# A change to a kernel

A Trainium2 kernel in raw Bass. Each change is traced through the code before it is run; then its result is given, and at the end why.

## The inputs

From the reference program:

~~~python
D_MODEL = 1024
BATCH = 1
SEQ = 256
DEPTH = 1
N_META = 16
HEAD_DIM = 64
SWA_Q_HEADS = D_MODEL // (2 * HEAD_DIM)
SWA_KV_HEADS = max(SWA_Q_HEADS // 4, 1)
SWA_GROUP = SWA_Q_HEADS // SWA_KV_HEADS
FOX_HEADS = D_MODEL // (2 * HEAD_DIM)
SWA_Q_W = SWA_Q_HEADS * HEAD_DIM
SWA_KV_W = SWA_KV_HEADS * HEAD_DIM
FOX_W = FOX_HEADS * HEAD_DIM
D_MIX = SWA_Q_W + FOX_W
OFF_QA = SWA_Q_W
OFF_KA = OFF_QA + SWA_KV_W
OFF_VA = OFF_KA + SWA_KV_W
OFF_QB = OFF_VA + FOX_W
OFF_KB = OFF_QB + FOX_W
OFF_VB = OFF_KB + FOX_W
D_PROJ = OFF_VB + FOX_HEADS
WINDOW = 128
BLOCK = 128
N_BUCKETS = 32
MAX_DISTANCE = 128
D_FF = -(-8 * D_MODEL // (3 * 256)) * 256
EPS = 1e-6
NEG_INF = -1e30
ROPE_THETA = 10000.0
NEG_INF_2 = -1e30
SWA_HEADS = 8
SWA_KV_HEADS_2 = 2
SWA_GROUP_2 = SWA_HEADS // SWA_KV_HEADS_2
SWA_HEAD_DIM = 64
SWA_WINDOW = 128
SWA_BLOCK = 128
MLA_HEADS = 8
MLA_Q_RANK = 256
MLA_KV_RANK = 128
MLA_NOPE_DIM = 64
MLA_ROPE_DIM = 32
MLA_V_DIM = 64
MLA_Q_BLOCK = 128
N_MOD = 6
def setup_inputs(seed=0):
    out = dict(first_inputs(seed))
    for name, value in second_inputs(seed + 1).items():
        if name != "x":
            out[name + "_2"] = value
    return out
def setup_inputs(seed=0):
    import zlib
    import numpy as np
    out = dict(_drawn_inputs(seed))
    spreads = {}
    factors = {'sinks': 8.0,
     'b_ada_2': 4.651,
     'swa_sink_2': 8.0,
     'mla_q_norm_2': 8.0,
     'mla_kv_norm_2': 8.0,
     'out_norm_swa_2': 102.644,
     'out_norm_mla_2': 106.204,
     'final_norm_2': 20.724,
     'w_peer_query_2': 5.998,
     'peer_sub_keys_2': 6.145,
     'peer_expert_u_2': 6.957,
     'peer_expert_v_2': 6.133}
    for name, (base, spread) in spreads.items():
        noise = np.random.default_rng([zlib.crc32(name.encode()), seed]).standard_normal(out[name].shape)
        drawn = base * np.exp(spread * noise) if base else spread * noise
        out[name] = __import__('jax').numpy.asarray(drawn.astype(out[name].dtype))
    for name, factor in factors.items():
        out[name] = (out[name] * factor).astype(out[name].dtype)
    return out
~~~

## The kernel

This version passes the check below. Parts that the changes do not touch are left out, as marked.

~~~python
from contextlib import ExitStack
import numpy as np
import concourse.bass as bass
from concourse import mybir
F32 = mybir.dt.float32
F32R = mybir.dt.float32r
BF16 = mybir.dt.bfloat16
U32 = mybir.dt.uint32
ALU = mybir.AluOpType
ACT = mybir.ActivationFunctionType
AX_X = mybir.AxisListType.X
P = 128
D = 1024
DC = D // P
SEQ = 256
META = 16
N1 = SEQ + META
N2 = SEQ
HEADS = 8
# ... lines 20 to 28 left out
NOPE = 64
ROPE = 32
QK = NOPE + ROPE
QR_C = 2
# ... lines 33 to 35 left out
TILE_COLS = [(0, P), (P, P), (2 * P, META)]
RING = 8
HIGHS = 4
LEAD = 3
ADA_FIRST = 24
N_QK1, N_V1, N_OUT, N_QK2, N_V2, N_QUERY, N_SUB = 13, 5, DC, 9, 1, 16, 2
N_FFN, N_DOWN, N_ADA = 2 * FC, FC, 6 * DC
# ... lines 43 to 46 left out
T_DOWN = T_FFN + N_FFN
T_QK2 = T_DOWN + N_DOWN
T_V2 = T_QK2 + N_QK2
T_OUT2 = T_V2 + N_V2
# ... lines 51 to 71 left out
VEC = {}
# ... lines 73 to 86 left out
CONST = {}
# ... lines 88 to 102 left out
def shape_constants():
    out = np.zeros((P, N_CONST), np.float32)
    def put(name, a):
        at, n = CONST[name]
# ... lines 107 to 113 left out
    for dim in (64, 32):
        half = dim // 2
# ... lines 116 to 119 left out
        rot = np.zeros((P, P), np.float32)
# ... lines 121 to 132 left out
    both = np.concatenate([k + P, k], 1)
# ... lines 134 to 141 left out
    for at, n, d0, u0 in (BIAS_OWN, BIAS_PREV, BIAS_META1, BIAS_META0, BIAS_MM):
# ... lines 143 to 145 left out
        if (at, n, d0, u0) in (BIAS_OWN, BIAS_PREV):
# ... lines 147 to 152 left out
def build(nc, x_t, weights, w_ada, cond_row, up_experts, down_experts, small, vectors, w_f, b_f, rel, const, scratch, out):
    ctx = ExitStack()
    with ctx:
        base = -(-nc.sbuf_base // 32) * 32
        top = [0]
        def put(name, shape, at=None, dt=F32):
            cols = int(np.prod(shape[1:]))
            if at is None:
                at = top[0]
# ... lines 162 to 167 left out
        x_high = put("x_high", [P, DC, N1], dt=F32R)
        x_low = put("x_low", [P, DC, N1], dt=F32R)
        resid = put("resid", [P, DC, N1])
        vec = put("vec", [P, N_VEC])
        modv = put("modv", [P, 6 * DC])
        eps = put("eps", [P, 1])
# ... lines 174 to 176 left out
        ones = put("ones", [P, P])
# ... lines 178 to 187 left out
        def cst(name, rows=P):
            at, n = CONST[name]
            return consts[0:rows, at - 2 * P:at - 2 * P + n]
        squares_at = top[0]
        squares = put("squares", [P, DC, N1])
        cond = put("cond", [P, D], top[0] - D)
        rstds = [put(f"rstd{i}", [P, N1]) for i in range(2)]
# ... lines 195 to 202 left out
        lin_out = put("lin_out", [P, DC, N1])
        ffn_at = top[0]
        qk = put("qk", [P, N_QK1, N1])
        k_mla = qk[:, 0:HEADS, 0:N2]
# ... lines 207 to 211 left out
        rope_tmp2 = put("rope_tmp2", [P, DC, N2], score_at)
# ... lines 213 to 222 left out
        normed = put("normed", [P, DC, N1], bias_at)
        rope_q = put("rope_q", [P, 5, N2], bias_at + DC * N1)
        q_mla = put("q_mla", [P, HEADS, N2], bias_at + DC * N1 + 5 * N2)
# ... lines 226 to 243 left out
        hot1 = [put(f"hot1_{at}", [P, 2, GROUP, HALF], at, BF16) for at in (last_keys, late1)]
        gated1 = [put(f"gated1_{at}", [P, 2, 3, GROUP, HALF], at + GROUP * HALF, BF16) for at in (last_keys, late1)]
        hot2 = [put(f"hot2_{at}", [P, 2, GROUP, KEYS], at, BF16) for at in (last_keys + 4 * GROUP * HALF, late2)]
        zeros = put("zeros", [P, 512], late2 + GROUP * KEYS)
        assert GROUP * (4 * HALF + KEYS) <= RING * N2 and 4 * GROUP * HALF <= 4 * N1 and GROUP * KEYS + 512 <= 4 * N1
        psum = ctx.enter_context(nc.psum_tensor("psum", [P, 8, 512], F32))
        bank = [psum[:, b, :] for b in range(8)]
        flat = psum[:, :, :].rearrange("p b n -> p (b n)")
        names = """
            first_landed consts_landed small_landed ones_set bias_summed bias_vec_set bias_vec_stored
            bias_tables_landed bias_flipped bias_taken squared norm_summed rstd_set normed_set
            high_set low_set pool_low_set tile_used x_high_set x_low_set proj_evacuated
            forget_done forget_set forget_exp cum_set cum_turned cum_q_set cum_spread fox_tables_set
# ... lines 257 to 263 stand in the diff
        """.split()
        s = {n: ctx.enter_context(nc.semaphore(n)) for n in names}
        x_landed = [ctx.enter_context(nc.semaphore(f"x_landed{i}")) for i in range(4)]
        landed = [ctx.enter_context(nc.semaphore(f"landed{i}")) for i in range(RING)]
        ada_landed = [ctx.enter_context(nc.semaphore(f"ada_landed{i}")) for i in range(2)]
        cond_landed = ctx.enter_context(nc.semaphore("cond_landed"))
        def vcol(name, j=0):
            at, n = VEC[name]
            assert j < n
            return vec[:, at + j:at + j + 1]
        R_F, R_QK1, R_V1 = 0, 1, 1 + N_QK1
        R_OUT1 = R_V1 + N_V1
        R_DOWN = R_OUT1 + DC
        R_QK2 = R_DOWN + DC
        R_V2 = R_QK2 + N_QK2
        R_OUT2 = R_V2 + N_V2
        R_QUERY = R_OUT2 + DC
# ... lines 281 to 283 left out
        def shape_of(u):
            kind, _, qt = units[u]
            q0, nq = TILE_COLS[qt]
# ... lines 287 to 289 left out
        def key_blocks(u):
# ... lines 291 to 294 left out
            return [(t, TILE_COLS[t][0] - k0, TILE_COLS[t][1]) for t in range(first, last)]
        flips = []
        for src, dst, rows in ((fox1, bias1, P), (fox0, bias0, P), (foxm, biasm, META)):
            src, dst = (a.rearrange("p h k -> p (h k)") for a in (src, dst))
            for c in range(0, src.shape[1], 512):
                n = min(512, src.shape[1] - c)
                flips.append((src[0:rows, c:c + n], dst[0:rows, c:c + n], rows, n))
# ... lines 302 to 305 left out
        def _(sp):
# ... lines 307 to 320 left out
            for q in range(4):
                sp.wait_ge(s["final_set"], q + 1)
                sp.dma_start(out[:, 2 * q:2 * q + 2, :], lin_out[:, 2 * q:2 * q + 2, 0:N2]).then_inc(s["out_stored"], 16)
            sp.wait_ge(s["out_stored"], 4 * 16)
        @block.gpsimd
        def _(pool):
            nc.gpsimd.memset(ones[:, :], 1.0).then_inc(s["ones_set"], 1)
            nc.gpsimd.memset(eps[:, :], EPS).then_inc(s["ones_set"], 1)
            pool.wait_ge(s["norm_summed"], 1)
# ... lines 330 to 335 left out
            def rows(section, nq, nk):
                at, _, _, u0 = section
# ... lines 338 to 356 left out
            def pool_low(t, i=0):
                n = split_of(t)
                pool.wait_ge(s["high_set"], i * RING + n + 1)
                nc.gpsimd.tensor_tensor(ring_low[:, t % RING, :], ring[:, t % RING, :], w_high[:, n % HIGHS, :].bitcast(F32),
                                        ALU.subtract).then_inc(s["pool_low_set"], 1)
# ... lines 362 to 364 left out
            def gate_rows(n, g, b, place):
# ... lines 366 to 368 left out
                nc.gpsimd.tensor_tensor(gated1[place][:, b], hot1[place][:, b].unsqueeze(1).broadcast_to(shape), gates,
                                        ALU.mult).then_inc(s["hot1_gated"], 1)
# ... lines 371 to 397 left out
            nc.gpsimd.memset(ones[:, :], 1.0).then_inc(s["ones_restored"], 1)
        @block.scalar
        def _(act):
            steps = [0]
            def step(ins):
                steps[0] += 1
                ins.then_inc(s["scalar_step"], 1)
            def settle():
                act.wait_ge(s["scalar_step"], steps[0])
            act.dma_start(vec[:, :], vectors).then_inc(s["first_landed"], 16)
            act.dma_start(w_f_sb, w_f).then_inc(s["first_landed"], 16)
            act.dma_start(bf_sb[0:HEADS, :], b_f).then_inc(s["first_landed"], 16)
            act.dma_start(rel_sb[0:BUCKETS, :], rel).then_inc(s["first_landed"], 16)
            act.dma_start(consts[0:BUCKETS, FEW_ROWS - 2 * P:], const[0:BUCKETS, FEW_ROWS:]).then_inc(s["first_landed"], 16)
            def square(src, at, n):
                chunks = src.shape[1]
# ... lines 414 to 422 stand in the diff
                norms[0] += len(sizes)
            def high(t):
                n = split_of(t)
                act.wait_ge(landed[t % RING], 16 * (t // RING + 1))
                if n >= HIGHS:
                    act.wait_ge(s["tile_used"], tile_of(n - HIGHS) + 1)
                nc.scalar.activation(w_high[:, n % HIGHS, :], ring[:, t % RING, :], ACT.Copy).then_inc(s["high_set"], 1)
# ... lines 430 to 435 left out
            def x_high_pair(src, q, n):
                c = slice(2 * q, 2 * q + 2)
                nc.scalar.activation(x_high[:, c, 0:n], src[:, c, 0:n], ACT.Copy).then_inc(s["x_high_set"], 1)
            def x_highs(src, n, first_normed):
                for q in range(4):
                    if first_normed is not None:
                        act.wait_ge(s["normed_set"], first_normed + q + 1)
                    x_high_pair(src, q, n)
            def evacuate(r, t, dst, src, scale=1.0, more=()):
                high_to(min(t + 1 + LEAD, T_SUB))
                act.wait_ge(s["tile_used"], t + 1)
                ins = nc.scalar.activation(dst, src, ACT.Copy, scale=scale)
                for d, f in more:
                    ins = nc.scalar.activation(d, f, ACT.Copy)
                ins.then_inc(s["proj_evacuated"], 1)
            act.wait_ge(s["ones_set"], 2)
            for q in range(4):
                act.wait_ge(x_landed[q], 16)
                square(resid[:, 2 * q:2 * q + 2, :], 2 * q, N1)
            high_to(LEAD)
            factors(N1, DC)
            x_highs(normed1, N1, 0)
            act.wait_ge(s["forget_done"], 1)
            nc.scalar.activation(f_work[0:HEADS, 0, :], bank[R_F % 4][0:HEADS, 0:N1], ACT.Copy).then_inc(s["proj_evacuated"], 1)
            act.wait_ge(s["forget_set"], 1)
            step(nc.scalar.activation(f_work[0:HEADS, 1, :], f_work[0:HEADS, 0, :], ACT.Abs))
            settle()
            step(nc.scalar.activation(f_work[0:HEADS, 2, :], f_work[0:HEADS, 1, :], ACT.Exp, scale=-1.0))
            settle()
            nc.scalar.activation(f_work[0:HEADS, 1, :], f_work[0:HEADS, 2, :], ACT.Ln, bias=ones[0:HEADS, 0:1]).then_inc(s["forget_exp"], 1)
# ... lines 466 to 470 left out
            for n, (_, dst, rows, cols) in enumerate(flips):
                act.wait_ge(s["bias_flipped"], n + 1)
                nc.scalar.activation(dst, bank[4 + n % 4][0:rows, 0:cols], ACT.Copy).then_inc(s["bias_taken"], 1)
# ... lines 474 to 478 left out
            def exps(u):
# ... lines 480 to 482 left out
                for h in range(4):
                    ins = nc.scalar.activation(score[u % 3][0:nq, h, 0:n], score[u % 3][0:nq, h, 0:n], ACT.Exp,
                                               bias=stats[u % 2][0:nq, 4 + h:5 + h],
# ... lines 486 to 506 left out
            def take_outputs(r0, last_tile):
                for j in range(DC):
                    evacuate(r0 + j, last_tile(j), lin_out[:, j, :], bank[(r0 + j) % 4][:, 0:N1])
                    if j % 2:
                        act.wait_ge(s["proj_evacuated"], r0 + j + 1)
                        square(lin_out[:, j - 1:j + 1, :], j - 1, N1)
            def resid_squares(n, before):
                for q in range(4):
                    act.wait_ge(s["resid_set"], before + q + 1)
                    square(resid[:, 2 * q:2 * q + 2, 0:n], 2 * q, n)
            act.wait_ge(s["cond_moved"], 1)
            take_outputs(R_OUT1, lambda j: T_OUT1 + j)
            factors(N1, DC)
            resid_squares(N1, 0)
            factors(N1, DC)
            x_highs(normed, N1, 4)
            def loop_high(i, t):
# ... lines 524 to 526 left out
                nc.scalar.activation(w_high[:, n % HIGHS, :], ring[:, t % RING, :], ACT.Copy).then_inc(s["high_set"], 1)
            def silu(j, k):
                act.wait_ge(s["tile_used"], j * 2 + T_FFN + 2)
                nc.scalar.activation(silu_sb[:, k, :], bank[2 * k][:, 0:N1], ACT.Silu).then_inc(s["silu_set"], 1)
            def ffn_highs(j, at, k):
                act.wait_ge(s["ffn_act_set"], j + 1)
                nc.scalar.activation(ffn_high[:, at, :], silu_sb[:, k:k + 1, :], ACT.Copy).then_inc(s["ffn_high_set"], 1)
            def silu_pair(i, k):
# ... lines 535 to 541 left out
                if not (unrolled and j == 0):
                    ffn_highs(j - 1, slice(j - 1, j) if unrolled else bass.ds(j - 1, 1), (k - 1) % 4)
# ... lines 544 to 546 left out
                for k in range(4):
                    silu_pair(i, k)
            for k in range(FC % 4):
                silu_pair(FC // 4, k)
            ffn_highs(FC - 1, slice(FC - 1, FC), (FC - 1) % 4)
            next_high[0] = T_DOWN + LEAD
            take_outputs(R_DOWN, lambda j: T_DOWN + (j * FC + FC - 1) // DC)
# ... lines 554 to 589 stand in the diff
                square(mixed[:, 2 * q:2 * q + 2, 0:N2], 2 * q, N2)
            factors(N2, 4, 4)
            x_highs(normed, N2, 10)
            for j in range(DC):
                high_to(T_OUT2 + j + 1 + LEAD)
                if j % 2:
# ... lines 596 to 602 stand in the diff
            for tt in range(2):
                act.wait_ge(s["keys_scored"] if tt == 0 else s["tile_used"], 1 if tt == 0 else T_UP)
                nc.scalar.activation(keys_s[:, tt], flat[:, tt * 2048:(tt + 1) * 2048].rearrange("p (a n) -> p a n", n=P),
                                     ACT.Copy).then_inc(s["keys_evacuated"], 1)
            def gelu(e, at, k):
                act.wait_ge(s["tile_used"], e + T_UP + 1)
                nc.scalar.activation(acts[:, at, :], bank[4 + k][:, 0:N2].unsqueeze(1), ACT.Gelu).then_inc(s["gelu_set"], 1)
            high_to(T_UP + LEAD)
            for e in range(RING):
                high_to(T_UP + e + 1 + LEAD)
                gelu(e, slice(e, e + 1), e % 4)
# ... lines 614 to 624 left out
            nc.scalar.activation(choice_t, flat[:, 0:6 * P].rearrange("p (k n) -> p k n", k=3), ACT.Copy).then_inc(s["choice_t_set"], 1)
            gelus(HALF // RING, KEYS // RING - 1)
            act.wait_ge(s["gates_done"], GROUPS - RING)
            for k in range(RING):
                loop_high(KEYS // RING - 1, T_UP + k + LEAD)
                e = KEYS - RING + k
                gelu(e, slice(e, e + 1), k % 4)
            def picked_high(at, k):
                nc.scalar.activation(x_high[:, k:k + 1, 0:N2], acts[:, at, :], ACT.Copy).then_inc(s["picked_high_set"], 1)
# ... lines 634 to 639 left out
            for e in range(LEAD):
                picked_high(slice(e, e + 1), e % 4)
            down_operands(0, HALF // RING - 1)
            for e in range(HALF - RING, HALF):
                loop_high(0, T_DOWN_E + e + LEAD)
                if e + LEAD < HALF:
                    picked_high(slice(e + LEAD, e + LEAD + 1), (e + LEAD) % 4)
            act.wait_ge(s["gates_used"], 2 * GROUPS)
            for e in range(HALF, HALF + LEAD):
                picked_high(slice(e, e + 1), e % 4)
            down_operands(HALF // RING, KEYS // RING - 1)
            for e in range(KEYS - RING + LEAD, KEYS):
                loop_high(0, T_DOWN_E + e)
                picked_high(slice(e, e + 1), e % 4)
            resid_squares(N2, 8)
            factors(N2, DC)
        @block.tensor
        def _(pe):
            def wait_low(t, i=0):
                a_round = RING if t < T_UP else lows_until(t + RING) - lows_until(t)
                pe.wait_ge(s["pool_low_set" if by_pool(t) else "low_set"], i * a_round + lows_until(t))
            def tile(t):
                wait_low(t)
                return w_high[:, split_of(t) % HIGHS, :], ring_low[:, t % RING, :]
# ... lines 664 to 674 stand in the diff
                for q in range(4):
                    sum_pair(2 * q, range(DC), n)
            def bank_free(r):
                if r >= 4:
                    pe.wait_ge(s["proj_evacuated"], r - 3)
                return bank[r % 4]
            def layer(b, parts, n, new_input=None):
                high, low = parts
                for c in range(DC):
                    if new_input is not None and c % 2 == 0:
                        pe.wait_ge(s["x_low_set"], 4 * new_input + c // 2 + 1)
                    xh, xl = x_high[:, c, 0:n], x_low[:, c, 0:n]
# ... lines 687 to 692 left out
            def natural(r, t, tiles, src):
                b = bank_free(r)
                pe.wait_ge(landed[t % RING], 16 * (t // RING + 1))
                for q, (q0, nq) in enumerate(tiles):
                    for c in range(DC):
                        ins = nc.tensor.matmul(b[0:nq, q * P:(q + 1) * P], src[:, c, q0:q0 + nq], cut_cols(ring[:, t % RING, :], c),
                                               start=(c == 0), stop=(c == DC - 1))
                ins.then_inc(s["tile_used"], 1)
# ... lines 701 to 703 left out
            hot = cst("bucket", BUCKETS)
            nc.tensor.matmul(bank[4][0:HEADS, 0:512], rel_sb[0:BUCKETS, :], hot[:, 0:512], start=True, stop=True)
            nc.tensor.matmul(bank[5][0:HEADS, 0:N_BIAS - 512], rel_sb[0:BUCKETS, :], hot[:, 512:N_BIAS],
                             start=True, stop=True).then_inc(s["bias_summed"], 1)
            for c in range(DC):
                if c % 2 == 0:
                    pe.wait_ge(s["normed_set"], c // 2 + 1)
                ins = nc.tensor.matmul(bank[0][0:HEADS, 0:N1], w_f_sb[:, c, :], normed1[:, c, :], start=(c == 0), stop=(c == DC - 1))
# ... lines 712 to 716 left out
            for n, (src, _, rows, cols) in enumerate(flips):
                if n >= 4:
                    pe.wait_ge(s["bias_taken"], n - 3)
                nc.tensor.matmul(bank[4 + n % 4][0:rows, 0:cols], cst("flip")[0:rows, P - rows:P], src, start=True, stop=True).then_inc(s["bias_flipped"], 1)
            def spread(h):
# ... lines 722 to 724 left out
                nc.tensor.matmul(bank[5 + h % 2][:, 0:N1], sel[:, h, :], f_work[0:HEADS, 5, :], start=True, stop=True).then_inc(s["cum_spread"], 1)
# ... lines 726 to 738 left out
            def scores(u):
# ... lines 740 to 743 left out
                for h in range(4):
                    c, half = 2 * g + h // 2, h % 2
# ... lines 746 to 765 left out
            def attend(u):
# ... lines 767 to 772 left out
                for h in range(4):
                    c, half = 2 * g + h // 2, h % 2
# ... lines 775 to 789 left out
            pe.wait_ge(s["proj_evacuated"], R_OUT1)
            attention(0, len(units1))
            for j in range(DC):
                linear(R_OUT1 + j, T_OUT1 + j, N1, 1 if j == 0 else None)
                if j in (3, 5, 7):
                    sum_pair(j - 3, range(DC), N1)
            sum_pair(DC - 2, range(DC), N1)
            sum_squares(N1)
            def gate_up(i, k):
                for side in range(2):
# ... lines 800 to 803 left out
                    layer(bank[2 * k + side], (w_high[:, split_of(t) % HIGHS, :], ring_low[:, t % RING, :]), N1,
# ... lines 805 to 813 left out
            for j in range(DC):
# ... lines 815 to 819 left out
                    nc.tensor.matmul(b[:, 0:N1], high, ffn_low[:, f, :], start=False, stop=False)
                    ins = nc.tensor.matmul(b[:, 0:N1], low, ffn_high[:, f, :], start=False, stop=(f == FC - 1))
                    if n % DC == DC - 1:
                        ins.then_inc(s["tile_used"], 1)
                if j in (3, 5, 7):
                    sum_pair(j - 3, range(DC), N1)
            sum_pair(DC - 2, range(DC), N1)
# ... lines 827 to 869 stand in the diff
                    sum_pair(j - 3, range(DC), N2)
            sum_pair(DC - 2, range(DC), N2)
            for j in range(N_QUERY):
                linear(R_QUERY + j, T_QUERY + j, N2, 5 if j == 0 else None)
            pe.wait_ge(s["proj_evacuated"], R_QUERY + N_QUERY)
            for k in range(N_SUB):
                t = T_SUB + k
                pe.wait_ge(landed[t % RING], 16 * (t // RING + 1))
            for tt in range(2):
                for a in range(16):
                    ins = nc.tensor.matmul(flat[:, tt * 2048 + a * P:tt * 2048 + (a + 1) * P], query[:, a, tt * P:(tt + 1) * P],
# ... lines 881 to 886 left out
            def up(i, k, base=0):
# ... lines 888 to 891 left out
                layer(bank[4 + k % 4], (w_high[:, split_of(t) % HIGHS, :], ring_low[:, t % RING, :]), N2)
            def gate_matrices(n, b, place, late=False):
# ... lines 894 to 897 left out
                for q in range(GROUP):
                    for part in range(3):
                        ins = nc.tensor.matmul(bank[(4 if late else 0) + b][:, q * HALF:(q + 1) * HALF], hot2[place][:, b, q, :],
# ... lines 901 to 957 left out
        def _(dve):
            steps = [0]
            def step(ins):
                steps[0] += 1
                ins.then_inc(s["vector_step"], 1)
            def settle():
                dve.wait_ge(s["vector_step"], steps[0])
            def normalise(dst, src, gain, chunks, n, factor=rstd):
                for c in chunks:
                    ins = nc.vector.scalar_tensor_tensor(out=dst[:, c, 0:n], in0=src[:, c, 0:n], scalar=vcol(gain[0], gain[1] + c),
                                                         in1=factor[:, 0:n], op0=ALU.mult, op1=ALU.mult)
                return ins
            next_low = [0]
            def low(t):
                n = split_of(t)
                dve.wait_ge(s["high_set"], n + 1)
                nc.vector.tensor_tensor(ring_low[:, t % RING, :], ring[:, t % RING, :], w_high[:, n % HIGHS, :].bitcast(F32),
                                        ALU.subtract).then_inc(s["low_set"], 1)
            def low_to(t):
                while next_low[0] < t:
                    if not (next_low[0] in WHOLE or by_pool(next_low[0])):
                        low(next_low[0])
                    next_low[0] += 1
            def loop_low(i, t):
# ... lines 982 to 985 left out
                nc.vector.tensor_tensor(ring_low[:, t % RING, :], ring[:, t % RING, :], w_high[:, n % HIGHS, :].bitcast(F32),
                                        ALU.subtract).then_inc(s["low_set"], 1)
            def x_low_pair(k, q, src, n):
                dve.wait_ge(s["x_high_set"], 4 * k + q + 1)
                c = slice(2 * q, 2 * q + 2)
                nc.vector.tensor_tensor(x_low[:, c, 0:n], src[:, c, 0:n], x_high[:, c, 0:n].bitcast(F32), ALU.subtract).then_inc(s["x_low_set"], 1)
# ... lines 992 to 997 stand in the diff
                    if q < 4:
                        chunk_pair(q).then_inc(s["normed_set"], 1)
                    if q:
                        x_low_pair(k, q - 1, dst, n)
            def pair(q):
                return range(2 * q, 2 * q + 2)
            next_ada = [0]
            def modulation(n):
                for j in range(next_ada[0], min(next_ada[0] + n, N_ADA)):
# ... lines 1007 to 1012 left out
                    nc.vector.tensor_tensor_reduce(w, w, conds[j >= ADA_FIRST][:, :], 1.0, 0.0, ALU.mult, ALU.add, modv[:, j:j + 1]).then_inc(s["ada_used"], 1)
                next_ada[0] = min(next_ada[0] + n, N_ADA)
            dve.wait_ge(s["first_landed"], 16 * 5)
            low_to(LEAD)
# ... lines 1017 to 1019 left out
            m = cst("bmask", HEADS)
            nc.vector.tensor_tensor(bias_vec[0:HEADS, 0:512], bank[4][0:HEADS, :], m[:, 0:512], ALU.add).then_inc(s["bias_vec_set"], 1)
            nc.vector.tensor_tensor(bias_vec[0:HEADS, 512:N_BIAS], bank[5][0:HEADS, 0:N_BIAS - 512], m[:, 512:N_BIAS],
                                    ALU.add).then_inc(s["bias_vec_set"], 1)
            dve.wait_ge(s["proj_evacuated"], 1)
            nc.vector.tensor_scalar(f_work[0:HEADS, 0, :], f_work[0:HEADS, 0, :], bf_sb[0:HEADS, 0:1], None, ALU.add).then_inc(s["forget_set"], 1)
            step(nc.vector.memset(f_work[0:HEADS, 4, :], 1.0))
            dve.wait_ge(s["forget_exp"], 1)
            step(nc.vector.scalar_tensor_tensor(out=f_work[0:HEADS, 3, :], in0=f_work[0:HEADS, 0, :], scalar=0.0,
                                                in1=f_work[0:HEADS, 1, :], op0=ALU.min, op1=ALU.subtract))
            settle()
            before = None
            for t in (2, 1, 0):
                c0, n = TILE_COLS[t]
                if before is not None:
                    dve.wait_ge(s["cum_set"], 2 - t)
                nc.vector.tensor_tensor_scan(f_work[0:HEADS, 5, c0:c0 + n], f_work[0:HEADS, 4, c0:c0 + n], f_work[0:HEADS, 3, c0:c0 + n],
                                             0.0 if before is None else before, ALU.mult, ALU.add).then_inc(s["cum_set"], 1)
# ... lines 1038 to 1047 left out
            for h in range(HEADS):
# ... lines 1049 to 1054 left out
                nc.vector.scalar_tensor_tensor(out=foxm[0:META, h, :], in0=b[0:META, 2 * P:N1], scalar=cum_q[0:META, 2, h:h + 1],
                                               in1=cst("causalm", META), op0=ALU.add, op1=ALU.add).then_inc(s["fox_tables_set"], 1)
                if h % 2:
                    modulation(2)
            def add_bias(u):
# ... lines 1060 to 1062 left out
                src = psum[0:nq, 0:4, 0:nk]
# ... lines 1064 to 1066 left out
                if has_sink(u):
                    at = VEC["sinks1" if kind == 0 else "sinks2"][0] + 4 * g
# ... lines 1069 to 1084 left out
                nc.vector.tensor_scalar(st[0:nq, 4:8], st[0:nq, 0:4], -1.0, None, ALU.mult).then_inc(s["max_set"], 1)
            def divide(u):
# ... lines 1087 to 1091 left out
                nc.vector.tensor_tensor(score[u % 3][0:nq, :, 0:nk], score[u % 3][0:nq, :, 0:nk],
                                        st[0:nq, 12:16].unsqueeze(2).broadcast_to([nq, 4, nk]), ALU.mult).then_inc(s["probs_set"], 1)
            def take_mixed(u):
# ... lines 1095 to 1098 left out
                nc.vector.tensor_copy(mixed[:, c:c + 2, q0:q0 + nq],
                                      bank[7][:, 0:2 * P].rearrange("p (c q) -> p c q", q=P)[:, :, 0:nq]).then_inc(s["mixed_set"], 1)
# ... lines 1101 to 1110 left out
            def add_normed(gain):
                for q in range(5):
                    if q < 4:
                        step(normalise(lin_out, lin_out, (gain, 0), pair(q), N1))
                    if q:
                        dve.wait_ge(s["vector_step"], steps[0] - (q < 4))
                        c = slice(2 * q - 2, 2 * q)
                        nc.vector.tensor_tensor(resid[:, c, :], resid[:, c, :], lin_out[:, c, :], ALU.add).then_inc(s["resid_set"], 1)
# ... lines 1119 to 1125 left out
            layer_input(2, lambda q: normalise(normed, resid, ("pre_ffn", 0), pair(q), N1))
            def ffn_lows(j, at, k):
                dve.wait_ge(s["ffn_high_set"], j + 1)
                nc.vector.tensor_tensor(ffn_low[:, at, :], silu_sb[:, k:k + 1, :], ffn_high[:, at, :].bitcast(F32), ALU.subtract).then_inc(s["ffn_low_set"], 1)
            def gate_pair(i, k):
# ... lines 1131 to 1135 left out
                nc.vector.tensor_tensor(silu_sb[:, k, :], silu_sb[:, k, :], bank[2 * k + 1][:, 0:N1], ALU.mult).then_inc(s["ffn_act_set"], 1)
                if not (unrolled and j == 0):
                    ffn_lows(j - 1, slice(j - 1, j) if unrolled else bass.ds(j - 1, 1), (k - 1) % 4)
# ... lines 1139 to 1147 left out
            ffn_lows(FC - 1, slice(FC - 1, FC), (FC - 1) % 4)
            next_low[0] = T_DOWN + LEAD
            while next_low[0] < T_QK2 + LEAD:
                low_to(next_low[0] + 1)
# ... lines 1152 to 1154 left out
            step(nc.vector.tensor_tensor(modv[:, :], modv[:, :], vec[:, b0:b0 + 6 * DC], ALU.add))
            settle()
            for k in (1, 4):
                ins = nc.vector.tensor_scalar(modv[:, k * DC:(k + 1) * DC], modv[:, k * DC:(k + 1) * DC], 1.0, None, ALU.add)
            step(ins)
            dve.wait_ge(s["rstd_set"], 4)
            add_normed("post_ffn")
            def modulate(n, scale_at):
                for c in range(DC):
                    nc.vector.scalar_tensor_tensor(out=normed[:, c, 0:N2], in0=resid[:, c, 0:N2],
                                                   scalar=modv[:, scale_at + c:scale_at + c + 1],
# ... lines 1166 to 1202 stand in the diff
            for j in range(DC):
                r = R_OUT2 + j
                low_to(T_OUT2 + j + 1 + LEAD)
                dve.wait_ge(s["tile_used"], T_OUT2 + j + 1)
                ins = nc.vector.scalar_tensor_tensor(out=resid[:, j, 0:N2], in0=bank[r % 4][:, 0:N2], scalar=modv[:, 2 * DC + j:2 * DC + j + 1],
                                                     in1=resid[:, j, 0:N2], op0=ALU.mult, op1=ALU.add)
# ... lines 1209 to 1215 stand in the diff
            before_gates = T_UP + HALF - RING + LEAD
            def relief(columns):
                since[0] += columns + 60
                if since[0] > PACE and next_low[0] < before_gates:
                    since[0] -= PACE
                    low_to(next_low[0] + 1)
            def top16(src, other, values, where, n):
                for a in range(n):
                    step(nc.vector.max(values[:, a, 0:8], src[:, a, :]))
                    relief(src.shape[2])
                settle()
                for a in range(n):
                    step(nc.vector.max_index(where[:, a, 0:8].bitcast(U32), values[:, a, 0:8], src[:, a, :]))
                    relief(src.shape[2])
                for a in range(n):
                    step(nc.vector.match_replace(other[:, a, :], values[:, a, 0:8], src[:, a, :], LOWEST))
                    relief(src.shape[2])
                settle()
                for a in range(n):
                    step(nc.vector.max(values[:, a, 8:16], other[:, a, :]))
                    relief(src.shape[2])
                settle()
                for a in range(n):
                    step(nc.vector.max_index(where[:, a, 8:16].bitcast(U32), values[:, a, 8:16], other[:, a, :]))
                    relief(src.shape[2])
                settle()
            grid = [P, HEADS, TOPK, TOPK]
            iota16 = iota[:, 0:TOPK].unsqueeze(1).unsqueeze(1).broadcast_to(grid)
            dve.wait_ge(s["keys_evacuated"], 2)
            for tt in range(2):
                top16(keys_s[:, tt], spare, top_v, top_i, 16)
                step(nc.vector.tensor_copy(top_if[:, :, :], top_i[:, :, :].bitcast(U32)))
                tv = top_v[:, :, :].rearrange("p (h a) k -> p h a k", a=2)
                step(nc.vector.tensor_tensor(cand[:, :, :].rearrange("p h (a b) -> p h a b", b=TOPK),
                                             tv[:, :, 0, :].unsqueeze(3).broadcast_to(grid),
                                             tv[:, :, 1, :].unsqueeze(2).broadcast_to(grid), ALU.add))
                settle()
# ... lines 1253 to 1280 left out
            nc.vector.tensor_tensor(exps, exps, gate_sum[:, :].unsqueeze(2).broadcast_to([P, 2 * HEADS, TOPK]), ALU.mult).then_inc(s["gates_ready"], 1)
# ... lines 1282 to 1301 left out
            def apply_gates(n, g, b, first, late=0):
                dve.wait_ge(s["gates_done"], n + 1)
                a = acts[:, first:first + HALF, bass.ds(g * GROUP, GROUP)]
                nc.vector.tensor_tensor(a, a, bank[4 * late + b][:, 0:GROUP * HALF].rearrange("p (t n) -> p n t", n=HALF), ALU.mult).then_inc(s["gates_used"], 1)
# ... lines 1306 to 1326 left out
            def picked_low(e, at, k):
                dve.wait_ge(s["picked_high_set"], e + 1)
                nc.vector.tensor_tensor(x_low[:, k:k + 1, 0:N2], acts[:, at, :], x_high[:, k:k + 1, 0:N2].bitcast(F32),
                                        ALU.subtract).then_inc(s["picked_low_set"], 1)
# ... lines 1331 to 1371 left out
            for q in range(4):
                normalise(lin_out, resid, ("final", 0), pair(q), N2).then_inc(s["final_set"], 1)
# ... lines 1374 to 1428 left out
~~~

## The check

Each version is built for the chip and then run in the instruction-level simulator with its race detector on. The run must end, and the outputs must be finite and agree with the reference within bounds. A version can fail by a data race, a semaphore race, a deadlock, NaN or inf, wrong values, a read of memory that it has not written, or a refusal by the build. The simulator fills memory that was never written with NaN and refuses most reads of bytes that still belong to an earlier tile.

## Change 1, to the kernel above

~~~diff
--- before.py
+++ after.py
@@ -257,7 +257,7 @@
             cond_set cond_moved ada_used
             scores_done scores_read max_set exp_done probs_set probs_turned probs_t_set
             attended mixed_set modulated resid_set silu_set ffn_act_set ffn_high_set ffn_low_set
-            rot_done rope_set k_rope_set mla_up_done mla_up_set
+            shifted_set rot_done rope_set k_rope_set mla_up_done mla_up_set
             keys_scored keys_evacuated topk_set gate_exp_set gates_ready choice_turned choice_t_set
             gate_parts_set hot1_set hot2_set hot1_gated ones_restored gates_done gates_used gelu_set zeros_set
             picked_high_set picked_low_set final_set out_stored vector_step scalar_step
@@ -414,9 +414,9 @@
                 nc.scalar.activation(squares[:, at:at + chunks, 0:n], src, ACT.Square).then_inc(s["squared"], 1)
             norms = [0]
             def factors(n, *sizes):
+                act.wait_ge(s["norm_summed"], norms[0] + len(sizes))
                 for m, chunks in enumerate(sizes):
-                    act.wait_ge(s["norm_summed"], norms[0] + m + 1)
-                    step(nc.scalar.activation(rstds[m][:, 0:n], bank[7 - m][:, 0:n], ACT.Ln, bias=eps[:, 0:1], scale=1.0 / (chunks * P)))
+                    step(nc.scalar.activation(rstds[m][:, 0:n], bank[7][:, m * N2:m * N2 + n], ACT.Ln, bias=eps[:, 0:1], scale=1.0 / (chunks * P)))
                 settle()
                 for m in range(len(sizes)):
                     nc.scalar.activation(rstds[m][:, 0:n], rstds[m][:, 0:n], ACT.Exp, scale=-0.5).then_inc(s["rstd_set"], 1)
@@ -554,36 +554,43 @@
             factors(N1, DC)
             resid_squares(N2, 4)
             factors(N2, DC)
-            def add_shift(n, at):
-                for q in range(5):
-                    if q < 4:
-                        for c in (2 * q, 2 * q + 1):
-                            act.wait_ge(s["modulated"], n * DC + c + 1)
-                            step(nc.scalar.activation(normed[:, c, 0:N2], normed[:, c, 0:N2], ACT.Identity,
-                                                      bias=modv[:, at + c:at + c + 1]))
-                    if q:
-                        act.wait_ge(s["scalar_step"], steps[0] - (2 if q < 4 else 0))
-                        x_high_pair(normed, q - 1, N2)
-            add_shift(0, 0)
+            def shifted(dst, c, at):
+                return nc.scalar.activation(dst, normed[:, c, 0:N2], ACT.Identity, bias=modv[:, at + c:at + c + 1])
+            def shifted_highs(n, at):
+                for c in range(DC):
+                    act.wait_ge(s["modulated"], n * DC + c + 1)
+                    ins = shifted(x_high[:, c, 0:N2], c, at)
+                    if c % 2:
+                        ins.then_inc(s["x_high_set"], 1)
+            shifted_highs(0, 0)
             for j in range(N_QK2):
                 r = R_QK2 + j
                 evacuate(r, T_QK2 + j, qk[:, j, 0:N2], bank[r % 4][:, 0:N2], scale=0.125 if j < 4 else 1.0)
+                if j < DC:
+                    shifted(lin_out[:, j, 0:N2], j, 0).then_inc(s["shifted_set"], 1)
+                if j == 6:
+                    act.wait_ge(s["proj_evacuated"], r + 1)
+                    square(qk[:, 5:7, 0:N2], 0, N2)
+                if j == 7:
+                    act.wait_ge(s["proj_evacuated"], r + 1)
+                    square(qk[:, 7:8, 0:N2], 2, N2)
+            factors(N2, QR_C, 1)
             b = bank[R_V2 % 4][:, 0:2 * P].rearrange("p (t n) -> p t n", n=P)
             evacuate(R_V2, T_V2, v_nat[:, 0:2, 0:P], b)
-            act.wait_ge(s["proj_evacuated"], R_QK2 + N_QK2)
-            square(qk[:, 5:7, 0:N2], 0, N2)
-            square(qk[:, 7:8, 0:N2], 2, N2)
-            factors(N2, QR_C, 1)
-            act.wait_ge(s["mla_up_done"], 1)
-            nc.scalar.activation(q_mla[0:QK, :, :], flat[0:QK, 0:HEADS * N2].rearrange("p (h n) -> p h n", n=N2),
-                                 ACT.Copy, scale=float(QK) ** -0.5).then_inc(s["mla_up_set"], 1)
-            act.wait_ge(s["mla_up_done"], 2)
+            def heads(half):
+                return slice(4 * half, 4 * half + 4), flat[:, 1024 * half:1024 * (half + 1)].rearrange("p (h n) -> p h n", n=N2)
+            for half in range(2):
+                h, src = heads(half)
+                act.wait_ge(s["mla_up_done"], half + 1)
+                nc.scalar.activation(q_mla[0:QK, h, :], src[0:QK], ACT.Copy, scale=float(QK) ** -0.5).then_inc(s["mla_up_set"], 1)
+            act.wait_ge(s["mla_up_done"], 3)
             nc.scalar.activation(v_nat[:, 0:2, P:P + HEADS * DH],
                                  flat[:, 2048:3072].rearrange("p (t n) -> p t n", n=512), ACT.Copy).then_inc(s["mla_up_set"], 1)
-            act.wait_ge(s["mla_up_done"], 3)
             act.wait_ge(s["rope_set"], 2)
-            nc.scalar.activation(k_mla[0:NOPE, :, :], flat[0:NOPE, 0:HEADS * N2].rearrange("p (h n) -> p h n", n=N2),
-                                 ACT.Copy).then_inc(s["mla_up_set"], 1)
+            for half in range(2):
+                h, src = heads(half)
+                act.wait_ge(s["mla_up_done"], half + 4)
+                nc.scalar.activation(k_mla[0:NOPE, h, :], src[0:NOPE], ACT.Copy).then_inc(s["mla_up_set"], 1)
             attention(len(units1), len(units))
             act.wait_ge(s["mixed_set"], len(units))
             for q in range(4):
@@ -596,7 +603,7 @@
                     act.wait_ge(s["proj_evacuated"], R_OUT2 + j + 1)
                     square(resid[:, j - 1:j + 1, 0:N2], j - 1, N2)
             factors(N2, DC)
-            add_shift(1, 3 * DC)
+            shifted_highs(1, 3 * DC)
             for j in range(N_QUERY):
                 r = R_QUERY + j
                 evacuate(r, T_QUERY + j, query[:, j, :], bank[r % 4][:, 0:N2])
@@ -664,11 +671,11 @@
             def cut_cols(a, c):
                 return a[:, c * P:(c + 1) * P]
             squared = [0]
-            def sum_pair(at, of, n, b=7, width=2):
+            def sum_pair(at, of, n, col=0, width=2):
                 squared[0] += 1
                 pe.wait_ge(s["squared"], squared[0])
                 for c in range(at, at + width):
-                    ins = nc.tensor.matmul(bank[b][:, 0:n], ones[:, :], squares[:, c, 0:n], start=(c == of[0]), stop=(c == of[-1]))
+                    ins = nc.tensor.matmul(bank[7][:, col:col + n], ones[:, :], squares[:, c, 0:n], start=(c == of[0]), stop=(c == of[-1]))
                 if c == of[-1]:
                     ins.then_inc(s["norm_summed"], 1)
             def sum_squares(n):
@@ -827,43 +834,51 @@
             sum_squares(N2)
             for j in range(N_QK2):
                 linear(R_QK2 + j, T_QK2 + j, N2, 3 if j == 0 else None)
-            natural(R_V2, T_V2, TILE_COLS[0:2], normed)
+                if j == 6:
+                    pe.wait_ge(s["proj_evacuated"], R_QK2 + 5)
+                    for c in range(5):
+                        ins = nc.tensor.matmul(flat[:, 2048 + c * N2:2048 + (c + 1) * N2], cst("rot64"), qk[:, c, 0:N2], start=True, stop=True)
+                    ins.then_inc(s["rot_done"], 1)
             sum_pair(0, range(QR_C), N2)
-            sum_pair(2, range(2, 3), N2, 6, 1)
-            pe.wait_ge(s["proj_evacuated"], R_OUT2)
-            for j in range(5):
-                ins = nc.tensor.matmul(flat[:, j * N2:(j + 1) * N2], cst("rot64"), qk[:, j, 0:N2], start=True, stop=True)
-            ins.then_inc(s["rot_done"], 1)
-            nc.tensor.matmul(bank[4][:, 0:N2], cst("rot32"), qk[:, 8, 0:N2], start=True, stop=True).then_inc(s["rot_done"], 1)
+            sum_pair(2, range(2, 3), N2, N2, 1)
+            pe.wait_ge(s["shifted_set"], DC)
+            natural(R_V2, T_V2, TILE_COLS[0:2], lin_out)
+            pe.wait_ge(s["proj_evacuated"], R_V2)
+            pe.wait_ge(s["rope_set"], 1)
+            nc.tensor.matmul(bank[6][:, N2:2 * N2], cst("rot32"), qk[:, 8, 0:N2], start=True, stop=True).then_inc(s["rot_done"], 1)
             w_q = small_sb[:, 0:QR_C * HEADS * QK].rearrange("p (c n) -> p c n", c=QR_C)
             w_kv = small_sb[:, QR_C * HEADS * QK:2560].rearrange("p (h n) -> p h n", h=HEADS)
             pe.wait_ge(s["small_landed"], 16)
-            pe.wait_ge(s["rope_set"], 1)
+            pe.wait_ge(s["proj_evacuated"], R_OUT2)
             pe.wait_ge(s["normed_set"], 9)
-            for h in range(HEADS):
-                for c in range(QR_C):
-                    ins = nc.tensor.matmul(flat[0:QK, h * N2:(h + 1) * N2], w_q[:, c, h * QK:(h + 1) * QK], normed[:, c, 0:N2],
-                                           start=(c == 0), stop=(c == QR_C - 1))
-            ins.then_inc(s["mla_up_done"], 1)
-            pe.wait_ge(s["rope_set"], 2)
+            for half in range(2):
+                for h in range(4 * half, 4 * half + 4):
+                    for c in range(QR_C):
+                        ins = nc.tensor.matmul(flat[0:QK, h * N2:(h + 1) * N2], w_q[:, c, h * QK:(h + 1) * QK], normed[:, c, 0:N2],
+                                               start=(c == 0), stop=(c == QR_C - 1))
+                ins.then_inc(s["mla_up_done"], 1)
             pe.wait_ge(s["normed_set"], 10)
             for t in range(2):
                 ins = nc.tensor.matmul(bank[4 + t][:, :], normed[:, 2, t * P:(t + 1) * P], w_kv[:, :, NOPE:NOPE + DH], start=True, stop=True)
             ins.then_inc(s["mla_up_done"], 1)
-            pe.wait_ge(s["mla_up_set"], 1)
-            for h in range(HEADS):
-                ins = nc.tensor.matmul(flat[0:NOPE, h * N2:(h + 1) * N2], w_kv[:, h, 0:NOPE], normed[:, 2, 0:N2], start=True, stop=True)
-            ins.then_inc(s["mla_up_done"], 1)
-            pe.wait_ge(s["mla_up_set"], 3)
+            for half in range(2):
+                pe.wait_ge(s["mla_up_set"], half + 1)
+                for h in range(4 * half, 4 * half + 4):
+                    ins = nc.tensor.matmul(flat[0:NOPE, h * N2:(h + 1) * N2], w_kv[:, h, 0:NOPE], normed[:, 2, 0:N2], start=True, stop=True)
+                ins.then_inc(s["mla_up_done"], 1)
             rot = cst("rot32")[0:QK, 0:QK]
-            for h in range(HEADS):
-                ins = nc.tensor.matmul(flat[0:QK, h * N2:(h + 1) * N2], rot, q_mla[0:QK, h, :], start=True, stop=True)
-            ins.then_inc(s["rot_done"], 1)
-            pe.wait_ge(s["rope_set"], 3)
+            for half in range(2):
+                pe.wait_ge(s["mla_up_set"], half + 3)
+                for h in range(4):
+                    at = 2048 * (1 - half) + h * N2
+                    ins = nc.tensor.matmul(flat[0:QK, at:at + N2], rot, q_mla[0:QK, 4 * half + h, :], start=True, stop=True)
+                ins.then_inc(s["rot_done"], 1)
+            pe.wait_ge(s["mla_up_set"], 5)
+            pe.wait_ge(s["rope_set"], 4)
             pe.wait_ge(s["k_rope_set"], 1)
             attention(len(units1), len(units))
             for q in range(4):
-                sum_pair(2 * q, range(0, 4) if q < 2 else range(4, 8), N2, 7 if q < 2 else 6)
+                sum_pair(2 * q, range(0, 4) if q < 2 else range(4, 8), N2, 0 if q < 2 else N2)
             for j in range(DC):
                 linear(R_OUT2 + j, T_OUT2 + j, N2, 4 if j == 0 else None)
                 if j in (3, 5, 7):
@@ -992,6 +1007,13 @@
             def x_lows(k, src, n):
                 for q in range(4):
                     x_low_pair(k, q, src, n)
+            def shifted_lows(k, at):
+                for c in range(DC):
+                    dve.wait_ge(s["x_high_set"], 4 * k + c // 2 + 1)
+                    ins = nc.vector.scalar_tensor_tensor(out=x_low[:, c, 0:N2], in0=normed[:, c, 0:N2], scalar=modv[:, at + c:at + c + 1],
+                                                         in1=x_high[:, c, 0:N2].bitcast(F32), op0=ALU.add, op1=ALU.subtract)
+                    if c % 2:
+                        ins.then_inc(s["x_low_set"], 1)
             def layer_input(k, chunk_pair, dst=normed):
                 n = N1 if k < 3 else N2
                 for q in range(5):
@@ -1166,37 +1188,43 @@
                                                    in1=rstd[:, 0:N2], op0=ALU.mult, op1=ALU.mult).then_inc(s["modulated"], 1)
             dve.wait_ge(s["rstd_set"], 5)
             modulate(0, DC)
-            x_lows(3, normed, N2)
-            low_to(T_OUT2 + LEAD)
+            shifted_lows(3, 0)
+            low_to(T_QK2 + 7)
             cos, sin = (cst(n).unsqueeze(1).broadcast_to([P, 5, N2]) for n in ("cos64", "sin64"))
             dve.wait_ge(s["proj_evacuated"], R_QK2 + 5)
             step(nc.vector.tensor_tensor(rope_q[:, 0:5, :], qk[:, 0:5, 0:N2], cos, ALU.mult))
+            low_to(T_QK2 + 8)
             dve.wait_ge(s["rot_done"], 1)
-            step(nc.vector.tensor_tensor(rope_tmp2[:, 0:5, :], flat[:, 0:5 * N2].rearrange("p (a n) -> p a n", n=N2), sin, ALU.mult))
+            step(nc.vector.tensor_tensor(rope_tmp2[:, 0:5, :], flat[:, 2048:2048 + 5 * N2].rearrange("p (a n) -> p a n", n=N2), sin, ALU.mult))
+            low_to(T_QK2 + N_QK2)
             settle()
             nc.vector.tensor_tensor(rope_q[:, 0:5, :], rope_q[:, 0:5, :], rope_tmp2[:, 0:5, :], ALU.add).then_inc(s["rope_set"], 1)
-            dve.wait_ge(s["rope_set"], 1)
-            rr = slice(NOPE, QK)
-            dve.wait_ge(s["rot_done"], 2)
-            step(nc.vector.tensor_tensor(rope_tmp2[rr, 0, :], bank[4][rr, 0:N2], cst("sin32")[rr, :], ALU.mult))
-            step(nc.vector.tensor_tensor(rope_tmp2[rr, 1, :], qk[rr, 8, 0:N2], cst("cos32")[rr, :], ALU.mult))
-            settle()
-            nc.vector.tensor_tensor(rope_tmp2[rr, 5, :], rope_tmp2[rr, 0, :], rope_tmp2[rr, 1, :], ALU.add).then_inc(s["rope_set"], 1)
-            dve.wait_ge(s["rope_set"], 2)
             dve.wait_ge(s["rstd_set"], 6)
             normalise(normed, qk[:, 5:7, :], ("q_norm", 0), range(QR_C), N2).then_inc(s["normed_set"], 1)
             dve.wait_ge(s["rstd_set"], 7)
             nc.vector.scalar_tensor_tensor(out=normed[:, 2, 0:N2], in0=qk[:, 7, 0:N2], scalar=vcol("kv_norm"), in1=rstds[1][:, 0:N2],
                                            op0=ALU.mult, op1=ALU.mult).then_inc(s["normed_set"], 1)
+            dve.wait_ge(s["rope_set"], 1)
+            rr = slice(NOPE, QK)
+            dve.wait_ge(s["rot_done"], 2)
+            step(nc.vector.tensor_tensor(rope_tmp2[rr, 0, :], bank[6][rr, N2:2 * N2], cst("sin32")[rr, :], ALU.mult))
+            step(nc.vector.tensor_tensor(rope_tmp2[rr, 1, :], qk[rr, 8, 0:N2], cst("cos32")[rr, :], ALU.mult))
+            settle()
+            nc.vector.tensor_tensor(rope_tmp2[rr, 5, :], rope_tmp2[rr, 0, :], rope_tmp2[rr, 1, :], ALU.add).then_inc(s["rope_set"], 1)
+            dve.wait_ge(s["rope_set"], 2)
             dve.wait_ge(s["normed_set"], 10)
             nc.vector.tensor_copy(k_mla[rr, :, :], rope_tmp2[rr, 5:6, :].broadcast_to([ROPE, HEADS, N2])).then_inc(s["k_rope_set"], 1)
-            cos, sin = (cst(n)[rr, :].unsqueeze(1).broadcast_to([ROPE, HEADS, N2]) for n in ("cos32", "sin32"))
             dve.wait_ge(s["k_rope_set"], 1)
-            dve.wait_ge(s["rot_done"], 3)
-            step(nc.vector.tensor_tensor(rope_tmp2[rr, :, :], flat[rr, 0:HEADS * N2].rearrange("p (a n) -> p a n", n=N2), sin, ALU.mult))
-            step(nc.vector.tensor_tensor(q_mla[rr, :, :], q_mla[rr, :, :], cos, ALU.mult))
-            settle()
-            nc.vector.tensor_tensor(q_mla[rr, :, :], q_mla[rr, :, :], rope_tmp2[rr, :, :], ALU.add).then_inc(s["rope_set"], 1)
+            for half in range(2):
+                h = slice(4 * half, 4 * half + 4)
+                cos, sin = (cst(n)[rr, :].unsqueeze(1).broadcast_to([ROPE, 4, N2]) for n in ("cos32", "sin32"))
+                dve.wait_ge(s["rot_done"], half + 3)
+                step(nc.vector.tensor_tensor(q_mla[rr, h, :], q_mla[rr, h, :], cos, ALU.mult))
+                src = flat[rr, 2048 * (1 - half):2048 * (1 - half) + 1024].rearrange("p (a n) -> p a n", n=N2)
+                step(nc.vector.tensor_tensor(rope_tmp2[rr, h, :], src, sin, ALU.mult))
+                settle()
+                nc.vector.tensor_tensor(q_mla[rr, h, :], q_mla[rr, h, :], rope_tmp2[rr, h, :], ALU.add).then_inc(s["rope_set"], 1)
+            low_to(T_OUT2 + LEAD)
             attention(len(units1), len(units))
             dve.wait_ge(s["rstd_set"], 9)
             layer_input(4, lambda q: normalise(normed, mixed, ("out_norm", 0), pair(q), N2, rstds[q // 2]))
@@ -1209,7 +1237,7 @@
                 ins.then_inc(s["proj_evacuated"], 1)
             dve.wait_ge(s["rstd_set"], 10)
             modulate(1, 4 * DC)
-            x_lows(5, normed, N2)
+            shifted_lows(5, 3 * DC)
             low_to(T_UP + LEAD)
             since = [0]
             PACE = 1700
~~~

### Trace

1. Hunks in order.
- Names: adds the semaphore `shifted_set`.
- ACT `factors`: one wait for all sums; reads `bank[7][:, m*N2:m*N2+n]` instead of `bank[7-m]`.
- ACT `add_shift` becomes `shifted_highs`, which writes `x_high` directly and leaves `normed` unshifted; the shifted copy goes to `lin_out`; squares and `factors(N2, QR_C, 1)` move earlier; `q_mla` and `k_mla` copies split in halves (`mla_up_done`, `mla_up_set` reach 5).
- ACT second call: `shifted_highs(1, 3*DC)`.
- PE `sum_pair`: always bank 7, column `col`.
- PE: rot64 moves to `flat[2048:3328]` at j == 6; `natural` reads `lin_out`; rot32 goes to `bank[6][:, 256:512]`; up-projections and rotations in halves.
- DVE: new `shifted_lows`.
- DVE rope: `low_to` split, new PSUM sources, normalise moved ahead of the k rope, q rope in halves.
- DVE second call: `shifted_lows(5, 3*DC)`.

2. Bank 7, two groups. With N2 = 256 the groups take columns 0..255 and 256..511; calls with N1 = 272 have m = 0 only. Does the second `start` spoil the first? The Trainium skill, "PSUM — Partial Sum Buffer", states that a first matmul clears written-bits over the bank, not data. `sum_pair(0, range(2))` stops at c = 1 before the column-256 group starts; in the output norm q = 0, 1 finish before q = 2. The finished sum survives. ACT reads bank 7 only after `norms[0] + len(sizes)`, so no PE write overlaps. The next bank 7 writer (attention) follows `normed_set` 10, which follows `rstd_set` 7.

3. `shifted_highs` and `shifted_lows`. ACT waits `modulated` c+1, writes `x_high[c]`, increments at c = 1, 3, 5, 7: `x_high_set` 13..16 for k = 3. DVE waits 4·3 + c//2 + 1 = 13, 13, 14, ..., 16 and increments `x_low_set` four times, as `x_lows` did; k = 5 gives 21..24. The value is (normed + shift) − high. Both engines only read `normed`, and DVE's read follows its own `modulate` through ACT's wait. The F32R output from ACT and the `bitcast(F32)` operand in SBUF are the forms of `x_high_pair` and `x_low_pair`; all operands start at partition 0.

4. `lin_out`. ACT writes chunk j for j = 0..7, `shifted_set` reaches 8, PE waits DC = 8 before `natural`. The previous reader `add_normed("post_ffn")` precedes `resid_set`, the squares, `rstd_set` 5 and `modulated`, which ACT has waited on. The final `normalise(lin_out, ...)` is far behind `tile_used` of T_V2.

5. `normed` overwritten. DVE writes chunks 0, 1 after `rstd_set` 6 and chunk 2 after 7. ACT read those chunks in `shifted` at j = 0..2, before `factors` on its queue, and `settle()` inside `factors` waits on later ACT instructions. `natural` no longer reads `normed`. DVE's `shifted_lows` reads are covered by `x_low_set` → PE → `rot_done` 1. Ordered.

6. Deadlock in the projection loop? PE at j = 6 waits `proj_evacuated` ≥ R_QK2+5 (evacuations 0..4), which need only tiles 0..4. DVE gives lows up to tile T_QK2+6, waits evacuation 4, gives the low of tile 7, waits `rot_done` 1 (PE after tile 6), then the low of tile 8. Low 7 needs high 7, made by `evacuate` j = 4 (`high_to(t+4)` reaches tile 7); high 8 comes at j = 5. At j = 8 ACT's `high_to` reaches T_QK2+11 = T_OUT2+1; with T_V2 read whole, those highs wait on tiles about four splits back, all ≤ 7 and used. `evacuate(R_V2)` makes high T_OUT2+2, needing tile 8, used. ACT's `factors` waits on PE sums issued after tile 8 and needing `squared` from j = 6, 7. `natural` needs `proj_evacuated` ≥ r−3, already done. `low_to(T_OUT2+LEAD)` finds all three highs made. `high_to`, `linear` and `WHOLE` are left out. No cycle appears.

7. rot64 in banks 4, 5 and columns 0..255 of bank 6 (2048 + 5·256 = 3328). Projections use `bank[r % 4]`, so no overlap. Earlier FFN readers of banks 4..6 precede the down projection through `ffn_low`. DVE reads after `rot_done` 1. The `qk[0:5]` reads follow the R_QK2+5 wait.

8. rot32. PE waits evacuation of chunk 8 (R_V2 = R_QK2+9) and `rope_set` 1, which follows DVE's `settle()` over the bank 4..6 read. DVE reads after `rot_done` 2. Closed by `pe.wait_ge(s["rope_set"], 1)`.

9. q and v projections. q writes banks 0, 1 (half 0) and 2, 3 (half 1) after `proj_evacuated` ≥ R_OUT2. ACT reads banks 0, 1 at `mla_up_done` 1 while PE writes 2, 3: disjoint. The removed `pe.wait_ge(s["rope_set"], 2)` guarded bank 4, which rot32 has left; v writes banks 4, 5, last read before `rope_set` 1. `mla_up_done`: 1, 2 q; 3 v; 4, 5 k. `mla_up_set`, all from ACT in order: 1, 2 q; 3 v; 4, 5 k.

10. k projection. Half 0 writes banks 0, 1 after `mla_up_set` 1, half 1 banks 2, 3 after 2, each behind the copy that read them. ACT's write of `k_mla[0:64]` aliases `qk[0:8]`: readers are DVE cos and normalise (before `rope_set` 2 on the DVE queue, ACT waits 2), PE rot64, and ACT squares (through `squared`). DVE's `k_mla[rr]` copy follows `normed_set` 10. Chunk 8 lies outside `k_mla`.

11. q rotation. Half 0: at = 2048..3071, banks 4, 5, after `mla_up_set` 3 (v copied, q half 0 set). Half 1: at = 0..1023, banks 0, 1, after 4 (k half 0 copied); ACT meanwhile reads banks 2, 3. DVE half 0 waits `rot_done` 3 and reads 2048, half 1 waits 4 and reads 0: matching. The in-place cos write follows PE's read of that half. Slot 5 of `rope_tmp2` is overwritten in half 1 after `k_rope_set` 1. Halves use disjoint slots. Attention waits `mla_up_set` 5, `rope_set` 4, `k_rope_set` 1, covering every bank.

12. Aliasing of `rope_tmp2` (`score_at`) with `squares`, now used earlier: `squares` is placed by its own `put`; `score_at` is defined in lines left out. Squares at j = 6 overwrite chunks 0, 1, last read by the sum before `rstd_set` 5. `squared` counts keep their order on both engines.

13. Weighing. Every counter matches between producer and waiter, and each moved PSUM access has an ordering wait. The riskiest new access is the rot32 write into bank 6 beside DVE's read of rot64 chunk 4, closed by `pe.wait_ge(s["rope_set"], 1)`; next is the shared bank 7, closed by the single `norm_summed` wait. No fault follows from the printed lines; the version is expected to pass.

Verdict before the run: it passes the check (chance of passing: 77 in 100).

### Result

The version passed the check.

## Why change 1 passed

A near version failed with a data race:

~~~text
PsumBankConflict: PSUM bank conflict (core 0): Activation READ(psum) and the earlier PE WRITE(psum) both use PSUM bank 7, partitions 0-31, and nothing orders them: the earlier instruction is PE instruction #2742 and engine Activation is only synchronized with PE instructions through #2741.
Prior Instruction I-5050 :  PE Matmult wait:S[squared]>=22 out=[dt.float32@psum_set+3840:[[4096, 128], [1, 256]]] in=[dt.float32@squares_66_set+544:[[2176, 128], [1, 256]], dt.float32@ones_60_set:[[128, 128], [1, 128]]] start_tensor_calc=True stop_tensor_calc=True tile_size=(128, 128) tile_position=(0, 0)  update:S[norm_summed]++1
[cut]
~~~

From that version to this one:

~~~diff
--- before.py
+++ after.py
@@ -415,6 +415,6 @@
             norms = [0]
             def factors(n, *sizes):
+                act.wait_ge(s["norm_summed"], norms[0] + len(sizes))
                 for m, chunks in enumerate(sizes):
-                    act.wait_ge(s["norm_summed"], norms[0] + m + 1)
                     step(nc.scalar.activation(rstds[m][:, 0:n], bank[7][:, m * N2:m * N2 + n], ACT.Ln, bias=eps[:, 0:1], scale=1.0 / (chunks * P)))
                 settle()
@@ -845,4 +845,5 @@
             natural(R_V2, T_V2, TILE_COLS[0:2], lin_out)
             pe.wait_ge(s["proj_evacuated"], R_V2)
+            pe.wait_ge(s["rope_set"], 1)
             nc.tensor.matmul(bank[6][:, N2:2 * N2], cst("rot32"), qk[:, 8, 0:N2], start=True, stop=True).then_inc(s["rot_done"], 1)
             w_q = small_sb[:, 0:QR_C * HEADS * QK].rearrange("p (c n) -> p c n", c=QR_C)
@@ -857,5 +858,4 @@
                                                start=(c == 0), stop=(c == QR_C - 1))
                 ins.then_inc(s["mla_up_done"], 1)
-            pe.wait_ge(s["rope_set"], 1)
             pe.wait_ge(s["normed_set"], 10)
             for t in range(2):
~~~

The change moves both norm sums of a two-size `factors` call into one PSUM bank. `sum_pair` now writes `bank[7][:, col:col + n]`: the `QR_C` sum takes columns 0..255 and `sum_pair(2, range(2, 3), N2, N2, 1)` takes columns 256..511. The passing kernel was protected by separate banks, since `bank[7 - m]` put the second sum in bank 6 and a wait per sum was enough.

The Trainium skill, "PSUM — Partial Sum Buffer", gives the rule: two engines on one bank and quadrant collide even at disjoint columns. ACT may therefore read bank 7 only when both sums are complete, and `act.wait_ge(s["norm_summed"], norms[0] + len(sizes))` ensures that.

The near version kept `norms[0] + m + 1`, so the m = 0 read waited for the first sum alone. Its message names the PE side: I-5050 writes `psum_set+3840`, which is 7·512 + 256, and reads `squares_66_set+544`, chunk 2 at 272 columns a chunk. It carries both start and stop and increments `norm_summed`, so it is the width-1 sum. ACT was synchronized "through #2741", one instruction short of #2742. The ACT instruction is cut from the message; by the code it is the m = 0 `Ln` over `bank[7][:, 0:256]`, since its wait ends at the first sum's last matmul, issued just before the width-1 sum, and the m = 1 read waits for that sum itself. On a chip the skill page gives a collision error and wrong reads for such an overlap (not run).

The trace in hindsight. The forecast was right. Step 2 decided it: "ACT reads bank 7 only after `norms[0] + len(sizes)`" names the wait that the near version lacked. One detail of step 6 is off by one: with T_V2 read whole, the high of T_OUT2+2 lies four splits after tile 7, so it needs tile 7 and not tile 8; the conclusion of no cycle stands. Step 13 ranked bank 7 second, behind the rot32 write into bank 6; the near run failed on bank 7. The near version also had `pe.wait_ge(s["rope_set"], 1)` after the rot32 matmul instead of before it; its message does not name bank 6, so the run does not test that wait or the ranking. Step 6 rested on the left-out `high_to`, `linear` and `WHOLE`. Step 12 rested on the left-out `score_at`, and step 2's "next bank 7 writer (attention)" on the left-out body of `attend`. The pass settles these doubts for the simulator: no deadlock and no race was reported.

To carry over. When two matmul results move from separate PSUM banks into column ranges of one bank and quadrant, check that the reader's first access waits for the last PE write there, not only for the write to its own columns, or that each later PE write there waits for that read, as the rot32 write into bank 6 does.
